# A change to a kernel

A Trainium2 kernel in raw Bass. Each change is traced through the code before it is run; then its result is given, and at the end why.

## The inputs

From the reference program:

~~~python
D_MODEL = 1024
BATCH = 1
SEQ = 512
DEPTH = 1
N_META = 16
SB_BLOCK = 128
PAD = SB_BLOCK - N_META
SB_HEADS = 8
SB_HEAD_DIM = 64
SB_WIDTH = SB_HEADS * SB_HEAD_DIM
DN_HEADS = 8
DN_HEAD_DIM = 64
DN_WIDTH = DN_HEADS * DN_HEAD_DIM
DN_CONV = 4
DN_CHUNK = 64
PEER_HEADS = 8
PEER_N_KEYS = 128
PEER_N_EXPERTS = PEER_N_KEYS * PEER_N_KEYS
PEER_QUERY_DIM = 256
PEER_HALF = PEER_QUERY_DIM // 2
PEER_TOPK = 16
PEER_TOKEN_BLOCK = 256
EPS = 1e-6
IN_SPLITS = [SB_WIDTH, SB_WIDTH, SB_WIDTH, 3 * DN_WIDTH, DN_WIDTH, DN_HEADS, DN_HEADS, D_MODEL, D_MODEL]
IN_COLS = sum(IN_SPLITS)
kernel_name = "hybrid_stickbreak_gdn_peer_block"
_drawn_inputs = setup_inputs
def setup_inputs(seed: int = 0) -> dict:
    key = jax.random.key(seed)
    ks = jax.random.split(key, 20)
    f32 = jnp.float32
    def nrm(k, shape, s):
        return jax.random.normal(k, shape, f32) * s
    dt = jnp.exp(jax.random.uniform(ks[8], (DEPTH, DN_HEADS), f32, np.log(1e-3), np.log(1e-1)))
    return {
        "x": nrm(ks[0], (BATCH, SEQ, D_MODEL), 1.0),
        "meta_tokens": nrm(ks[1], (N_META, D_MODEL), 1.0),
        "norm1_g": 1.0 + nrm(ks[2], (DEPTH, D_MODEL), 0.02),
        "w_in": nrm(ks[3], (DEPTH, D_MODEL, IN_COLS), D_MODEL ** -0.5),
        "sb_q_norm_g": 1.0 + nrm(ks[4], (DEPTH, SB_HEAD_DIM), 0.02),
        "sb_k_norm_g": 1.0 + nrm(ks[5], (DEPTH, SB_HEAD_DIM), 0.02),
        "dn_conv_w": nrm(ks[6], (DEPTH, DN_CONV, 3 * DN_WIDTH), DN_CONV ** -0.5),
        "dn_a_log": jnp.log(jax.random.uniform(ks[7], (DEPTH, DN_HEADS), f32, 1.0, 16.0)),
        "dn_dt_bias": dt + jnp.log(-jnp.expm1(-dt)),
        "dn_out_norm_g": 1.0 + nrm(ks[9], (DEPTH, DN_HEAD_DIM), 0.02),
        "w_sb_out": nrm(ks[10], (DEPTH, SB_WIDTH, D_MODEL), SB_WIDTH ** -0.5),
        "w_dn_out": nrm(ks[11], (DEPTH, DN_WIDTH, D_MODEL), DN_WIDTH ** -0.5),
        "w_o": nrm(ks[12], (DEPTH, D_MODEL, D_MODEL), D_MODEL ** -0.5),
        "norm2_g": 1.0 + nrm(ks[13], (DEPTH, D_MODEL), 0.02),
        "peer_w_q": nrm(ks[14], (DEPTH, D_MODEL, PEER_HEADS * PEER_QUERY_DIM), D_MODEL ** -0.5),
        "peer_sub_keys": nrm(ks[15], (DEPTH, 2, PEER_N_KEYS, PEER_HALF), PEER_HALF ** -0.5),
        "peer_u": nrm(ks[16], (DEPTH, PEER_N_EXPERTS, D_MODEL), D_MODEL ** -0.5),
        "peer_v": nrm(ks[17], (DEPTH, PEER_N_EXPERTS, D_MODEL), 0.5),
    }
def setup_inputs(seed=0):
    import zlib
    import numpy as np
    out = dict(_drawn_inputs(seed))
    spreads = {}
    factors = {'sb_q_norm_g': 4.344, 'sb_k_norm_g': 4.16, 'dn_out_norm_g': 2.833}
    for name, (base, spread) in spreads.items():
        noise = np.random.default_rng([zlib.crc32(name.encode()), seed]).standard_normal(out[name].shape)
        drawn = base * np.exp(spread * noise) if base else spread * noise
        out[name] = __import__('jax').numpy.asarray(drawn.astype(out[name].dtype))
    for name, factor in factors.items():
        out[name] = (out[name] * factor).astype(out[name].dtype)
    return out
~~~

## The kernel

This version passes the check below. Parts that the changes do not touch are left out, as marked.

~~~python
import itertools
import math
from contextlib import ExitStack
import concourse.bass as bass
from concourse import mybir
ALU = mybir.AluOpType
ACT = mybir.ActivationFunctionType
F32 = mybir.dt.float32
F32R = mybir.dt.float32r
F16 = mybir.dt.float16
U32 = mybir.dt.uint32
AX_X = mybir.AxisListType.X
P = 128
D = 1024
DC = D // P
META = 16
SEQ = 512
TOK = META + SEQ
NT = SEQ // P
HEADS = 8
HD = 64
PAIRS = HEADS // 2
# ... lines 23 to 26 left out
LEVELS = 7
def tile_rows(n):
    return META if n == 0 else P
def tile_cols(n):
    return (0, META) if n == 0 else (META + (n - 1) * P, META + n * P)
def both(ap, count):
    p, w = ap.shape
    return ap.rearrange("p (a w) -> p a w", a=1).broadcast_to([p, count, w])
class Turn:
    def __init__(self, eng, sem):
        self.eng, self.sem, self.base, self.count = eng, sem, 0, 0
# ... lines 38 to 40 left out
    def wait(self):
        self.eng.wait_ge(self.sem, self.base + self.count)
# ... lines 43 to 68 left out
PAIR_CHUNKS = ("dq", "dk", "dv", "z", "k", "q")
FIRST = len(PAIR_CHUNKS)
GATES_PER_PAIR = (3, 3, 3, 7)
def chunk_list():
    chunks = [(kind, 0) for kind in PAIR_CHUNKS]
    gate = 0
    for i in range(PAIRS):
        chunks += [("gate", gate + g) for g in range(GATES_PER_PAIR[i])]
        gate += GATES_PER_PAIR[i]
        if i + 1 < PAIRS:
            chunks += [(kind, i + 1) for kind in PAIR_CHUNKS]
    assert gate == GATES
    return chunks
# ... lines 82 to 87 stand in the diff
    return max([b for b in range(j) if set(chunk_banks(b)) & set(chunk_banks(j))], default=None)
ATT = [(e, kb) for e in range(2) for kb in range(NT, -1, -1)]
DIAG = [x for x in ATT if x[1] > 0]
LEVEL_TILES = [(l, n) for l in range(LEVELS) for n in range(NT + 1) if n > 0 or l < 4]
STEP_TILES = [x for x in LEVEL_TILES if x[0] > 0]
# ... lines 93 to 103 left out
class Plan:
    def __init__(self):
        room = [("start", 8), ("sums", 4), ("grow1", 3), ("sums2", 4), ("grow2", 3), ("grow3", 3), ("grow4", 3),
                ("turned", 6)]
        room += [(("kk", n), 2) for n in range(NT + 1)] + [("inverse0", 4)]
        for u, (unit, a) in enumerate(UNITS):
# ... lines 110 to 116 stand in the diff
        j, k, ended = FIRST, 0, {b: -2 for b in range(FIRST)}
        for at, (i, name, count) in enumerate(order):
            if name == "end":
# ... lines 120 to 126 stand in the diff
                k, count = k + n, count - n
                if k == DC:
                    ended[j] = at
                    if j + 2 < len(CHUNKS):
                        self.split.setdefault((i, name), []).append(j + 2)
                    if name == "end":
                        self.take.setdefault((i, name), []).append(j)
                    else:
                        self.take.setdefault(order[at + 1][:2], []).append(j)
# ... lines 136 to 141 stand in the diff
        sb = lambda name, shape, dt=F32: c["sb"](own, name, shape, dt)
        sem = lambda name: own.enter_context(nc.semaphore(name))
        def in_place(name, low_name, shape):
            with ExitStack() as raw:
                whole = c["sb"](raw, name, shape)
            return whole, sb(low_name, shape, F32R)
        c["levels"], c["iota_int"] = sb("levels", [P, LEVELS, P]), sb("iota_int", [P, P], mybir.dt.int32)
        c["conv_w"] = sb("conv_w", [P, 3, PAIRS, 4])
# ... lines 150 to 153 left out
        proj = sb("proj", [P, 4, TOK])
        qz = sb("qz", [P, 2, SEQ])
# ... lines 156 to 166 left out
        os_, zs = sb("o_raw", [P, SEQ]), sb("z_silu", [P, SEQ])
# ... lines 168 to 176 left out
        sq = norm_work[:, 0:4 * TOK].rearrange("p (s t) -> p s t", t=TOK)
        rt = norm_work[:, 4 * TOK:8 * TOK].rearrange("p (s t) -> p s t", t=TOK)
        a_ = norm_work[:, 0:2 * A_COLS].rearrange("p (e t) -> p e t", t=A_COLS)
        conv_work = sb("conv_work", [P, 4 * TOK])
        conv = conv_work[:, 0:3 * TOK].rearrange("p (w t) -> p w t", t=TOK)
        sp_ = conv_work[:, 0:2 * SEQ].rearrange("p (s t) -> p s t", t=SEQ)
        acc = conv_work[:, 2 * SEQ:4 * SEQ].rearrange("p (s t) -> p s t", t=SEQ)
        qn, kn = qz[:, 0, :], proj[:, 0, :]
        act_, act_r = in_place("conv_act", "soft_hi", [P, 3, TOK])
        kq, kq_r = in_place("kq", "later_hi", [P, NT + 1, 2, P])
# ... lines 187 to 189 left out
        egr = sb("exp_g_row", [P, NT + 1, P])
        kbg, ktl, vb = (sb(name, [P, NT + 1, P]) for name in ("kbg", "k_tail", "v_beta"))
        rows_all, rows_r = in_place("rows_all", "soft_lo", [P, 2, 2, TOK])
# ... lines 193 to 196 left out
        mtat = sb("mtat", [P, NT + 1, 2, 2, P])
        mtc, levels_c = sb("mt_blocks", [P, NT + 1, 2, HD]), sb("level_blocks", [P, LEVELS, HD])
        ml = sb("level_mt", [P, 2, NT + 1, 2, HD])
        x0 = sb("inverse", [P, NT + 1, 2, 2, HD])
        xt = sb("inverse_t", [P, NT + 1, 2, P])
        pt = sb("packed_t", [P, NT + 1, 2 * HD])
        yp, ys0 = sb("y", [P, NT + 1, 2, 2, HD // 2]), sb("y_meta", [P, 2, META])
        wt = egr
# ... lines 205 to 207 left out
        bank = own.enter_context(nc.psum_tensor("psB", [P, 8, 512], F32))
        names = """consts_ready levels_set iota_set gain_scaled x_hi x_lo squared square_used sums_ready sums_done
# ... lines 210 to 216 stand in the diff
            z_ready z_scores z_ln z_soft soft_split later_summed later_high later_ready cumulated att_exp att_out masks_ready
            att_stored pair_done o_normed o_final state_blank att_inputs state_decayed""".split()
        S = {name: sem(name) for name in names}
# ... lines 220 to 223 left out
        rows_stored, rows_loaded = c["dma_sem"]("rows_stored"), c["dma_sem"]("rows_loaded")
        gate_stored = [sem(f"gate_stored{s}") for s in range(2)]
        mixed_stored = [sem(f"mixed_stored{s}") for s in range(2)]
        act_steps, dve_steps, pool_steps = sem("act_steps"), sem("dve_steps"), sem("pool_steps")
        block = own.enter_context(nc.Block())
        small = c["small"]
# ... lines 230 to 236 stand in the diff
                   y_copied=len(STEP_TILES), x_products=len(STEP_TILES), x_updated=len(STEP_TILES), wt_ready=1,
                   wt_copied=1, v_new_ready=5, v_new_copied=5, o_ready=1, state_product=4, state_ready=4, o_copied=1,
                   o_squared=1, o_sum=1, o_log=1, o_root=1, z_ready=1, z_scores=10, z_ln=10, z_soft=10,
                   soft_split=10, later_summed=8, later_high=8, later_ready=8, cumulated=10, att_exp=10, att_out=1, att_stored=1,
                   o_normed=1, o_final=1, state_blank=1, att_inputs=1, state_decayed=1)
        inc = lambda ins, name, by=1: ins.then_inc(S[name], by)
        def waiter(eng, i):
            def wait(name, k):
                eng.wait_ge(S[name], i * PER[name] + k)
# ... lines 246 to 268 left out
        def _(sp):
# ... lines 270 to 278 left out
            def store_gate(j):
                g_no = CHUNKS[j][1]
                sp.wait_ge(S["w_taken"], j + 1)
                sp.dma_start(gates_dram[g_no], gate_out[:, g_no % 2, :]).then_inc(gate_stored[g_no % 2], 16)
            def store_mixed(i):
# ... lines 284 to 286 left out
                sp.dma_start(mixed_dram[i + PAIRS], os_[:, :]).then_inc(mixed_stored[1], 16)
            for k in range(DC):
# ... lines 289 to 292 left out
                if k == 0:
                    sp.dma_start(c["small"][:, :], ap["small"]).then_inc(smalls, 16)
                    sp.dma_start(c["conv_w"][:, :, :, :], ap["conv_w"]).then_inc(smalls, 16)
# ... lines 296 to 306 left out
            for s in range(2):
                sp.wait_ge(gate_stored[s], 16 * GATES // 2)
                sp.wait_ge(mixed_stored[s], 16 * PAIRS)
        @block.gpsimd
        def _(pool):
# ... lines 312 to 343 left out
                turn(pool.tensor_copy(levels_c[rows, :, :], c["levels"][rows, :, rows]))
            turn.wait()
            inc(nc.gpsimd.nop(), "levels_set")
            def load_rows(i):
                if i:
                    pool.wait_ge(S["decay_beta"], PER["decay_beta"] * i)
                    pool.wait_ge(S["row_exp"], PER["row_exp"] * i)
                    pool.wait_ge(S["cumulated"], PER["cumulated"] * i)
                source = rows_dram[:, 2 * i:2 * i + 2, :].rearrange("k (a e) t -> a k e t", a=1)
                pool.dma_start(rows_all[:, :, :, :], source.broadcast_to([P, 2, 2, TOK])).then_inc(rows_loaded, 16)
# ... lines 354 to 360 left out
            for i in range(PAIRS):
# ... lines 362 to 368 left out
                def level(l):
                    for n in range(NT + 1):
                        if (l, n) not in LEVEL_TILES:
# ... lines 372 to 378 stand in the diff
                                                    both(levels_c[0:r, l, 0:cols], 2), ALU.mult), "level_ready")
                level(1)
                for unit, a in UNITS:
                    if unit == "level" and a + 1 < LEVELS - 1:
                        level(a + 1)
                    if unit == "soft" and ATT[a][1] > 0:
# ... lines 385 to 388 left out
                        if kb < NT:
                            wait("later_ready", d)
# ... lines 391 to 396 left out
                        elif a == 0:
                            wait("kk_used", NT + 1)
# ... lines 399 to 406 left out
        def _(act):
# ... lines 408 to 430 left out
            turn.then(nc.scalar.activation(rcol[:, :], bank[:, 6, 32:32 + NT + 1], ACT.Ln, bias=c["eps"][:, :],
                                           scale=1.0 / D))
# ... lines 433 to 437 left out
            for t, n in enumerate((1, 2, 3, 4, 0)):
                r = tile_rows(n)
                act.wait_ge(S["v_done"], t + 1)
                inc(nc.scalar.activation(v[0:r, n, 0:MID], bank[0:r, 2 * (t % 3), 0:MID], ACT.Copy,
                                         scale=rcol[0:r, n:n + 1]), "v_first")
# ... lines 443 to 458 left out
            for i in range(PAIRS):
                wait = waiter(act, i)
                split = lambda *name: split_at(act, hi, i, name[0] if len(name) == 1 else name)
                split("start")
                if i:
                    act.wait_ge(S["pair_done"], i)
# ... lines 465 to 510 stand in the diff
                    part = decays[0:r, n, :, 1, 0:r]
# ... lines 512 to 517 stand in the diff
                for n in range(NT + 1):
                    r = tile_rows(n)
# ... lines 520 to 527 left out
                for u, (unit, a) in enumerate(UNITS):
# ... lines 529 to 552 left out
                    elif unit == "z":
# ... lines 554 to 556 left out
                        if a == 0:
                            wait("kk_used", NT + 1)
# ... lines 559 to 575 left out
                for n in range(NT + 1):
                    r = tile_rows(n)
                    wait("v_new_ready", n + 1)
                    inc(nc.scalar.activation(vns[0:r, n, :], bank[0:r, v_bank(n), 0:P], ACT.Copy), "v_new_copied")
                    split("chain", n, 0)
# ... lines 581 to 586 stand in the diff
                wait("o_log", 1)
                inc(nc.scalar.activation(rt[:, 0, 0:SEQ], rt[:, 0, 0:SEQ], ACT.Exp, scale=-0.5), "o_root")
                split("end")
        @block.vector
        def _(dve):
# ... lines 592 to 597 left out
            def take(j):
# ... lines 599 to 613 left out
                else:
                    out = qz[:, 0 if kind == "q" else 1, :]
                    if kind == "z" and i:
                        dve.wait_ge(S["z_ready"], i)
# ... lines 618 to 641 stand in the diff
                dve.wait_ge(S["squared"], k + 1)
                inc(nc.vector.scalar_tensor_tensor(out=xl[:, k, :], in0=x[:, k, :], scalar=c["gains"][:, k:k + 1],
                                                   in1=xh[:, k, :].bitcast(F32), op0=ALU.mult, op1=ALU.subtract), "x_lo")
# ... lines 645 to 677 left out
            inc(nc.vector.scalar_tensor_tensor(out=g, in0=floor[:, :, 8:16], scalar=-1.0, in1=rates, op0=ALU.mult,
                                               op1=ALU.mult), "g_ready")
# ... lines 680 to 686 stand in the diff
            turn.then(nc.vector.tensor_copy(last_g, bank[:, 1, 0:40].rearrange("p (n h) -> p n h", h=HEADS)))
# ... lines 688 to 700 stand in the diff
            for i in range(PAIRS):
                wait = waiter(dve, i)
                def at(*name):
                    name = name[0] if len(name) == 1 else name
                    if name != "end":
                        for j in PLAN.take.get((i, name), ()):
                            take(j)
                        split_at(dve, lo, i, name)
                        return
                    for j in PLAN.take.get((i, name), ()):
                        if j + 2 in PLAN.split.get((i, name), ()):
                            lo(j + 2)
                        take(j)
# ... lines 714 to 720 stand in the diff
                    h = slice(e * HD, (e + 1) * HD)
                    last = nc.vector.tensor_copy(glp[h, :], scalars[h, 5, :, 2 * i + e])
                inc(last, "state_decayed")
                at("sums")
                def grow_rows(n):
                    r = tile_rows(n)
                    for e in range(2):
                        last = nc.vector.tensor_scalar(decays[0:r, n, e, 1, 0:r], rows_all[0:r, 0, e, slice(*tile_cols(n))],
                                                       scalars[0:r, 2, n, 2 * i + e:2 * i + e + 1], 0.0,
                                                       ALU.subtract, ALU.min)
                    inc(last, "decay_arg")
                def beta_decay(n):
                    r = tile_rows(n)
                    wait("decay_exp", n + 1)
                    inc(nc.vector.tensor_tensor(
# ... lines 736 to 761 stand in the diff
                wait("row_exp", 1)
                inc(nc.vector.tensor_tensor(qd[:, 1:, :], kq[:, 1:, 1, :], egr[:, 1:, :], ALU.mult), "qd_ready")
                wait("transposed", 1)
                for out, src, kind in ((kbg, 4, 3), (ktl, 4, 4), (vb, 2, 1)):
                    nc.vector.tensor_tensor(
                        out[:, 1:, :].rearrange("p n (e d) -> p n e d", e=2),
                        bank[:, src, :].rearrange("p (n e d) -> p n e d", e=2, d=HD),
# ... lines 769 to 778 left out
                for n in range(NT + 1):
# ... lines 780 to 782 left out
                    inc(nc.vector.tensor_tensor(
                        mtat[0:r, n, :, 0:w, 0:r],
# ... lines 785 to 804 stand in the diff
                        for n in range(NT + 1):
# ... lines 806 to 826 left out
                    elif unit == "soft":
# ... lines 828 to 830 left out
                        if a >= 2:
                            wait("cumulated", a - 1)
                            wait("later_ready", len([x for x in ATT[:a - 1] if x[1] > 0]))
# ... lines 834 to 845 left out
                    at("unit", u)
                wait("x_updated", len(STEP_TILES))
                for e in range(2):
# ... lines 849 to 854 stand in the diff
                        wait("state_product", n + 1)
                        if n == 0:
                            inc(nc.vector.tensor_copy(state[:, 1, :], bank[:, 3, 0:P]), "state_ready")
                        else:
                            wait("state_ready", n)
# ... lines 860 to 870 stand in the diff
                wait("o_normed", 1)
                wait("z_ready", 1)
                inc(nc.vector.tensor_tensor(os_[:, :], os_[:, :], zs[:, :], ALU.mult), "o_final")
# ... lines 874 to 877 left out
        def _(pe):
            mm = nc.tensor.matmul
# ... lines 880 to 885 stand in the diff
                        pe.wait_ge(S["w_taken"], before + 1)
# ... lines 887 to 944 left out
            for i in range(PAIRS):
                wait = waiter(pe, i)
                half = lambda e: slice(e * HD, (e + 1) * HD)
                def fill(*name):
                    for j, k0, k1 in PLAN.steps.get((i, name[0] if len(name) == 1 else name), ()):
                        for k in range(k0, k1):
                            step(j, k)
                def square_sums(s):
# ... lines 953 to 972 stand in the diff
                    nc.tensor.transpose(bank[:, 4, (n - 1) * P:n * P], kq[:, n, 0, :], c["ident"][:, :])
                    nc.tensor.transpose(bank[:, 2, (n - 1) * P:n * P], act_[:, 2, lo:hi], c["ident"][:, :])
                nc.tensor.transpose(bank[0:META, 5, 0:P], kq[:, 0, 0, 0:META], c["ident"][:, :])
                inc(nc.tensor.transpose(bank[0:META, 5, P:2 * P], act_[:, 2, 0:META], c["ident"][:, :]), "transposed")
                fill("turned")
                wait("kv_ready", 1)
                for n in range(NT + 1):
                    r, w = tile_rows(n), 2 if n else 1
                    if n >= 2:
                        wait("kk_used", n - 1)
# ... lines 983 to 987 left out
                for n in range(NT + 1):
# ... lines 989 to 991 left out
                    wait("xt_ready", n + 1)
# ... lines 993 to 997 left out
                for u, (unit, a) in enumerate(UNITS):
                    tiles = [n for n in range(NT + 1) if (a, n) in STEP_TILES]
                    if unit == "level":
                        for n in tiles:
                            t, r = STEP_TILES.index((a, n)), tile_rows(n)
                            if a < LEVELS - 1:
                                wait("level_ready", MASKED_TILES.index((a, n)) + 1)
                            if a == 1:
                                wait("x_ready", NT + 1)
                            else:
                                wait("x_updated", STEP_TILES.index((a - 1, n)) + 1)
# ... lines 1009 to 1034 left out
                    elif unit == "products":
                        for n in tiles:
# ... lines 1037 to 1041 left out
                            for e in range(2 if n == 0 else 0):
                                blocks = lambda w: made[0:r, (2 * w + e) * r // 2:(2 * w + e + 1) * r // 2].rearrange(
# ... lines 1044 to 1056 left out
                    elif unit == "z":
                        e, kb = ATT[a]
                        r, q0 = tile_rows(kb), first_query(kb)
# ... lines 1060 to 1065 stand in the diff
                                  skip_group_check=True)
                        if kb:
# ... lines 1068 to 1072 left out
                    elif unit == "cum":
# ... lines 1074 to 1080 left out
                        if kb < NT:
                            later = q0 + P if kb else 0
                            wait("later_ready", DIAG.index(ATT[a - 1]) + 1)
# ... lines 1084 to 1116 left out
                for n in range(NT + 1):
# ... lines 1118 to 1138 left out
                    if n:
                        for e in range(2):
                            last = mm(bank[half(e), 1, (n - 1) * P:n * P], vns[:, n, half(e)], mtat[:, n, e, 1, :],
                                      start=False, stop=True, skip_group_check=True)
# ... lines 1143 to 1148 stand in the diff
FEW = P
TILE_DOTS = 25
# ... lines 1151 to 1159 left out
BLOCK = 64
# ... lines 1161 to 1167 left out
HALF_ROWS = KEYS * BLOCK
# ... lines 1169 to 1172 left out
MIX, OUT, QUERY, U, V = 0, DC, 2 * DC, 4 * DC, 4 * DC + KEYS
def back(nc, c, ap, mix_gates, mixed, acts_dram, gates_dram, out):
    R = 4
    N = KEYS
    u_rows, v_dram = ap["peer_u_rows"], ap["peer_v"]
    with ExitStack() as own:
        sb = lambda name, shape, dt=F32: c["sb"](own, name, shape, dt)
        sem = lambda name: own.enter_context(nc.semaphore(name))
        h = sb("h", [P, DC, SEQ])
        xh, xl = sb("x2h", [P, DC, MANY], F32R), sb("x2l", [P, DC, MANY], F32R)
        raw = sb("raw", [P, R, D])
# ... lines 1184 to 1190 left out
        with ExitStack() as two:
# ... lines 1192 to 1194 left out
            sq, sq_sum = c["sb"](two, "h_squares", [P, 2, SEQ]), c["sb"](two, "h_square_sum", [P, SEQ])
# ... lines 1196 to 1214 left out
        at = 0
# ... lines 1216 to 1226 left out
        rows = [shared[:, b * HALF_ROWS:(b + 1) * HALF_ROWS].rearrange("p (j t) -> p j t", t=BLOCK) for b in range(2)]
# ... lines 1228 to 1268 left out
        S = {n: sem("e_" + n) for n in names}
        block = own.enter_context(nc.Block())
        @block.sync
        def _(sp):
            def load(s):
                r = s % R
                place = raw[:, r, :].rearrange("p (c i) -> p c i", i=P)
                if s >= V:
                    source, place = v_dram[chunk_at(s - V)], raw[:, r, :]
# ... lines 1278 to 1283 left out
                sp.dma_start(place, source).then_inc(loaded[r], 16)
# ... lines 1285 to 1290 left out
            def store_rows(b, part):
# ... lines 1292 to 1294 left out
                sp.dma_start(gates_dram[:, b, keys_of, :], rows[b % 2][:, keys_of, :]).then_inc(rows_stored[b % 2], 16)
# ... lines 1296 to 1335 left out
        def _(act):
            def hi(s):
# ... lines 1338 to 1340 left out
                nc.scalar.activation(wh[:, s % R, :], raw[:, s % R, :], ACT.Copy).then_inc(S["hi_done"], 1)
# ... lines 1342 to 1347 left out
            def square(m):
# ... lines 1349 to 1351 left out
                nc.scalar.activation(sq[:, m % 2, :] if m else sq_sum[:, :], h[:, m, :],
                                     ACT.Square).then_inc(S["h_squared"], 1)
                nc.scalar.activation(oh[:, m, :], h[:, m, :], ACT.Copy, scale=gain2(m)).then_inc(S["hg_hi"], 1)
# ... lines 1355 to 1366 left out
            def exponents(i):
                act.wait_ge(S["shifted"], i + 1)
                nc.scalar.activation(picked[:, 2, :], picked[:, 2, :], ACT.Exp).then_inc(S["exped"], 1)
            def move(p):
                b, n = divmod(p, PER_BLOCK)
                for g in range(2):
# ... lines 1373 to 1376 left out
                    nc.scalar.activation(rows[b % 2][:, :, t0:t0 + 4].rearrange("p j t -> p t j"),
                                         ps[:, 4 + g, :].rearrange("p (t j) -> p t j", j=KEYS), ACT.Copy,
                                         scale=1.0 / 4096).then_inc(S["gates_moved"], 1)
# ... lines 1380 to 1403 left out
            nc.scalar.activation(rstd[:, :], ps[:, 0, :], ACT.Ln, bias=c["eps"][:, :],
                                 scale=1.0 / D).then_inc(S["root_log"], 1)
            act.wait_ge(S["root_log"], 1)
            nc.scalar.activation(rstd[:, :], rstd[:, :], ACT.Exp, scale=-0.5).then_inc(S["rooted"], 1)
# ... lines 1408 to 1436 left out
        def _(pool):
# ... lines 1438 to 1444 left out
            def low(s):
                pool.wait_ge(S["lo_done"], s)
                pool.wait_ge(S["hi_done"], s + 1)
                nc.gpsimd.tensor_tensor(wl[:, s % R, :], raw[:, s % R, :], wh[:, s % R, :].bitcast(F32),
                                        ALU.subtract).then_inc(S["lo_done"], 1)
# ... lines 1450 to 1455 left out
            for m in range(DC):
                if m >= 2:
                    pool.wait_ge(S["h_ready"], m - 1)
                pool.dma_start(x[:, m % 2, :], ap["xT"][m][:, META:]).then_inc(x_loaded[m % 2], 16)
# ... lines 1460 to 1476 left out
        def _(dve):
            v = nc.vector
            def low(s):
                dve.wait_ge(S["hi_done"], s + 1)
                v.tensor_tensor(wl[:, s % R, :], raw[:, s % R, :], wh[:, s % R, :].bitcast(F32),
                                ALU.subtract).then_inc(S["lo_done"], 1)
            def mixed_row(k):
                dve.wait_ge(S["mixed_hi"], k + 1)
                v.tensor_tensor(ol[:, k, :], mixer_out[:, k, :], oh[:, k, :].bitcast(F32),
                                ALU.subtract).then_inc(S["mixed_lo"], 1)
            def mix_row(m):
                dve.wait_ge(S["mix_hi"], m + 1)
                v.tensor_tensor(ml_[:, m, :], parts[:, m % 2, 0, :], mh_[:, m, :].bitcast(F32),
                                ALU.subtract).then_inc(S["mix_lo"], 1)
            def gate(m):
# ... lines 1492 to 1497 left out
                v.tensor_tensor(parts[:, m % 2, 0, :], parts[:, m % 2, 0, :], parts[:, m % 2, 1, :],
                                ALU.add).then_inc(S["mix_ready"], 1)
            def residual(m):
                dve.wait_ge(S["chunk_used"], OUT + m + 1)
                dve.wait_ge(x_loaded[m % 2], 16 * (m // 2 + 1))
                v.tensor_tensor(h[:, m, :], x[:, m % 2, :], ps[:, 4 + m % 2, :], ALU.add).then_inc(S["h_ready"], 1)
# ... lines 1504 to 1507 left out
                v.scalar_tensor_tensor(out=ol[:, m, :], in0=h[:, m, :], scalar=gain2(m), in1=oh[:, m, :].bitcast(F32),
                                       op0=ALU.mult, op1=ALU.subtract).then_inc(S["hg_lo"], 1)
            def sum_squares(m):
# ... lines 1511 to 1513 left out
                v.tensor_tensor(sq_sum[:, :], sq_sum[:, :], sq[:, m % 2, :], ALU.add).then_inc(S["h_summed"], 1)
# ... lines 1515 to 1520 left out
            def norm_low(k):
                dve.wait_ge(S["x_hi"], k + 1)
                v.tensor_tensor(xl[:, k, :], normed[:, k % 2, FEW:], xh[:, k, :].bitcast(F32),
                                ALU.subtract).then_inc(S["x_lo"], 1)
# ... lines 1525 to 1536 left out
            count = 0
            def step(last):
# ... lines 1539 to 1541 left out
                dve.wait_ge(S["route_steps"], count)
# ... lines 1543 to 1815 left out
            def turn(i):
                pe.wait_ge(S["picked_ready"], i + 1)
                if i >= 2:
                    pe.wait_ge(S["taken"], i - 1)
                for k in range(3):
                    last = nc.tensor.transpose(ps[:, TURN_BANK, k * P:(k + 1) * P], picked[:, k, :], c["ident"][:, :])
                last.then_inc(S["turned"], 1)
# ... lines 1823 to 1851 left out
                        nc.tensor.matmul(ps[:, m, 0:FEW], few_y[:, m * P:(m + 1) * P], c["ident"][:, :], start=False,
                                         stop=True, skip_group_check=True).then_inc(S["y_done"], 1)
# ... lines 1854 to 1898 left out
def layouts(inputs):
# ... lines 1900 to 1902 left out
    def chunks(m):
        rows, cols = m.shape
# ... lines 1905 to 1939 left out
~~~

## The check

Each version is built for the chip and then run in the instruction-level simulator with its race detector on. The run must end, and the outputs must be finite and agree with the reference within bounds. A version can fail by a data race, a semaphore race, a deadlock, NaN or inf, wrong values, a read of memory that it has not written, or a refusal by the build. The simulator fills memory that was never written with NaN and refuses most reads of bytes that still belong to an earlier tile.

## Change 1, to the kernel above

~~~diff
--- before.py
+++ after.py
@@ -82,6 +82,8 @@
 CHUNKS = chunk_list()
 def chunk_banks(j):
     if CHUNKS[j][0] in PROJ_ROWS:
+        if j >= FIRST and CHUNKS[j][0] == "dq":
+            return (0, 1)
         return (4, 5) if j < FIRST and j % 2 else (6, 7)
     return (6 + j % 2,)
 def last_in_banks(j):
@@ -110,7 +112,7 @@
             room += [(("level", a), 2)] if unit == "level" else []
             room += [(("unit", u), 1 if unit == "cum" and UNITS[u + 1][0] == "z" else 0)]
         room += [("wt", 4)]
-        room += [(("chain", n, s), 4) for n in range(NT + 1) for s in range(2)] + [("end", 4)]
+        room += [(("chain", n, s), 4) for n in range(NT + 1) for s in range(2)] + [("onorm", 2), ("end", 4)]
         self.steps, self.split, self.take = {}, {}, {}
         quota = [FIRST + sum(GATES_PER_PAIR[:i + 1]) + FIRST * min(i + 1, PAIRS - 1) for i in range(PAIRS)]
         order = [(i, name, count) for i in range(PAIRS) for name, count in room]
@@ -120,7 +122,8 @@
                 count = 8 * len(CHUNKS)
             while count and j < quota[i]:
                 before = last_in_banks(j)
-                if k == 0 and ended[before] + 2 > at and not (name == "end" and ended[before] + 1 == at):
+                if k == 0 and before is not None and ended[before] + 2 > at and not (
+                        name == "end" and ended[before] + 1 == at):
                     break
                 n = min(count, DC - k)
                 self.steps.setdefault((i, name), []).append((j, k, k + n))
@@ -136,6 +139,8 @@
                     j, k = j + 1, 0
             assert name != "end" or j == quota[i], (i, j, quota[i])
         self.pair_of_end = {b: order[at][0] if at >= 0 else -1 for b, at in ended.items()}
+META_BANK = {1: 5, 3: 4}
+CONVOLVED_AT = {"wt": (0, 6), 0: (6, 7), 1: (7, 9), 2: (9, 11), 3: (11, 12)}
 PLAN = Plan()
 def front(nc, c, ap, gates_dram, mixed_dram, rows_dram):
     with ExitStack() as own:
@@ -210,7 +215,7 @@
             norm_logs norm_roots v_hi v_lo v_done v_first v_second ba_shifted ba_soft g_ready G_done G_taken tail_args
             exps_done scalars_done rate_done
             w_hi w_lo w_used w_taken
-            convolved silued squares norm_sums logs roots qk_ready transposed
+            convolved silued squares blocks_ready norm_sums logs roots qk_ready transposed
             kv_ready rows_turned rows_copied decay_arg decay_beta row_exp decay_exp decay_masked kk kk_used
             first_level qd_ready level_ready xt_ready x_transposed x_ready y_ready y_copied x_products x_updated wt_ready
             wt_copied v_new_ready v_new_copied o_ready state_product state_ready o_copied o_squared o_sum o_log o_root
@@ -230,7 +235,7 @@
         gq, gk, gdn = small[:, 16:17], small[:, 17:18], small[:, 18:19]
         a_log, dt_bias = small[:, 0:8], small[:, 8:16]
         g, beta, G, neg_beta_exp, tail, last_g = (scalars[:, k, :, :] for k in range(6))
-        PER = dict(convolved=3, silued=3, squares=4, norm_sums=4, logs=4, roots=4,
+        PER = dict(convolved=3, blocks_ready=5, silued=3, squares=4, norm_sums=4, logs=4, roots=4,
                    qk_ready=1, transposed=1, kv_ready=1, decay_arg=5, decay_beta=5,
                    row_exp=1, decay_exp=5, decay_masked=5, kk=5, kk_used=5, first_level=5, qd_ready=1,
                    level_ready=len(MASKED_TILES), xt_ready=5, x_transposed=5, x_ready=5, y_ready=len(STEP_TILES),
@@ -372,7 +377,7 @@
                             continue
                         r = tile_rows(n)
                         cols = min(r, HD)
-                        wait("xt_ready", n + 1)
+                        wait("blocks_ready", n + 1)
                         if l >= 3:
                             wait("y_ready", STEP_TILES.index((l - 2, n)) + 1)
                         inc(nc.gpsimd.tensor_tensor(ml[0:r, l % 2, n, :, 0:cols], mtc[0:r, n, :, 0:cols],
@@ -465,46 +470,37 @@
                 chunk_of = lambda kind: CHUNKS.index((kind, i)) + 1
                 def logs(s):
                     wait("norm_sums", s + 1)
-                    scale = 1.0 / HD if s < 2 else 1.0
+                    scale = 1.0 if s < 2 else 1.0 / HD
                     last = nc.scalar.activation(rt[:, s, META:], bank[:, s, :], ACT.Ln, bias=c["eps"][:, :], scale=scale)
                     if s % 2:
-                        at = META * (s // 2)
-                        last = nc.scalar.activation(rt[:, s, 0:META], bank[:, 5, at:at + META], ACT.Ln,
+                        last = nc.scalar.activation(rt[:, s, 0:META], bank[:, META_BANK[s], 0:META], ACT.Ln,
                                                     bias=c["eps"][:, :], scale=scale)
                     inc(last, "logs")
                 def inverse_root(s):
                     lo = 0 if s % 2 else META
                     wait("logs", s + 1)
                     inc(nc.scalar.activation(rt[:, s, lo:], rt[:, s, lo:], ACT.Exp, scale=-0.5), "roots")
+                for w in range(3):
+                    wait("convolved", w + 1)
+                    inc(nc.scalar.activation(act_[:, w, :], conv[:, w, :], ACT.Silu), "silued")
+                act.wait_ge(S["w_taken"], chunk_of("z"))
+                inc(nc.scalar.activation(zs[:, :], qz[:, 1, :], ACT.Silu), "z_ready")
+                nc.scalar.preload_act_table_set("natural_log_exp_and_others")
+                wait("silued", 2)
+                for w in range(2):
+                    inc(nc.scalar.activation(sq[:, w, :], act_[:, w, :], ACT.Square), "squares")
                 act.wait_ge(S["w_taken"], chunk_of("q"))
-                inc(nc.scalar.activation(sq[:, 0, META:], qz[:, 0, :], ACT.Square), "squares")
-                inc(nc.scalar.activation(sq[:, 1, :], proj[:, 0, :], ACT.Square), "squares")
+                inc(nc.scalar.activation(sq[:, 2, META:], qz[:, 0, :], ACT.Square), "squares")
+                inc(nc.scalar.activation(sq[:, 3, :], proj[:, 0, :], ACT.Square), "squares")
+                split("sums")
+                split("grow1")
                 logs(0)
                 logs(1)
                 inverse_root(0)
                 inverse_root(1)
-                split("sums")
-                for w in range(3):
-                    wait("convolved", w + 1)
-                    inc(nc.scalar.activation(act_[:, w, :], conv[:, w, :], ACT.Silu), "silued")
-                wait("silued", 2)
-                for w in range(2):
-                    inc(nc.scalar.activation(sq[:, 2 + w, :], act_[:, w, :], ACT.Square), "squares")
-                act.wait_ge(S["w_taken"], chunk_of("z"))
-                inc(nc.scalar.activation(zs[:, :], qz[:, 1, :], ACT.Silu), "z_ready")
-                nc.scalar.preload_act_table_set("natural_log_exp_and_others")
-                split("grow1")
                 logs(2)
                 logs(3)
-                inverse_root(2)
-                inverse_root(3)
                 split("sums2")
-                act.wait_ge(rows_loaded, 16 * (i + 1))
-                for e in range(2):
-                    h = slice(e * HD, (e + 1) * HD)
-                    last = nc.scalar.activation(egr[h, 1:, :], rows_all[h, 0, e, META:].rearrange("p (n t) -> p n t", t=P),
-                                                ACT.Exp)
-                inc(last, "row_exp")
                 for n in range(NT + 1):
                     r = tile_rows(n)
                     wait("decay_arg", n + 1)
@@ -512,6 +508,14 @@
                     inc(nc.scalar.activation(part, part, ACT.Exp), "decay_exp")
                     if n >= 2:
                         split(f"grow{n}")
+                act.wait_ge(rows_loaded, 16 * (i + 1))
+                for e in range(2):
+                    h = slice(e * HD, (e + 1) * HD)
+                    last = nc.scalar.activation(egr[h, 1:, :], rows_all[h, 0, e, META:].rearrange("p (n t) -> p n t", t=P),
+                                                ACT.Exp)
+                inc(last, "row_exp")
+                inverse_root(2)
+                inverse_root(3)
                 split("turned")
                 for n in range(NT + 1):
                     split("kk", n)
@@ -581,6 +585,7 @@
                     split("chain", n, 1)
                 wait("o_copied", 1)
                 inc(nc.scalar.activation(sq[:, 0, 0:SEQ], os_[:, :], ACT.Square), "o_squared")
+                split("onorm")
                 wait("o_sum", 1)
                 inc(nc.scalar.activation(rt[:, 0, 0:SEQ], bank[:, 3, :], ACT.Ln, bias=c["eps"][:, :],
                                          scale=1.0 / HD), "o_log")
@@ -618,24 +623,26 @@
                     if kind == "q" and i:
                         dve.wait_ge(S["z_scores"], 10 * i)
                 inc(nc.vector.tensor_tensor(out, bank[:, banks[0], :], rstd[:, META:], ALU.mult), "w_taken")
-            def convolve(i, ws):
-                done = {}
-                for j in range(3, -1, -1):
-                    for w in ws:
-                        raw, s = proj[:, w + 1, :], 3 - j
-                        tap = c["conv_w"][:, w, i, j:j + 1]
-                        if s == 0:
-                            dve.wait_ge(S["w_taken"], CHUNKS.index((("dq", "dk", "dv")[w], i)) + 1)
-                            turn(nc.vector.tensor_scalar(conv[:, w, :], raw, tap, None, ALU.mult))
-                        else:
-                            dve.wait_ge(dve_steps, done[w])
-                            last = nc.vector.scalar_tensor_tensor(out=conv[:, w, s:], in0=raw[:, 0:TOK - s], scalar=tap,
-                                                                  in1=conv[:, w, s:], op0=ALU.mult, op1=ALU.add)
-                            if j == 0:
-                                inc(last, "convolved")
-                            else:
-                                turn(last)
-                        done[w] = turn.count
+            tap_done = {}
+            def convolve_tap(i, s, w):
+                raw, j = proj[:, w + 1, :], 3 - s
+                tap = c["conv_w"][:, w, i, j:j + 1]
+                if s == 0:
+                    dve.wait_ge(S["w_taken"], CHUNKS.index((("dq", "dk", "dv")[w], i)) + 1)
+                    turn(nc.vector.tensor_scalar(conv[:, w, :], raw, tap, None, ALU.mult))
+                else:
+                    dve.wait_ge(dve_steps, tap_done[w])
+                    last = nc.vector.scalar_tensor_tensor(out=conv[:, w, s:], in0=raw[:, 0:TOK - s], scalar=tap,
+                                                          in1=conv[:, w, s:], op0=ALU.mult, op1=ALU.add)
+                    if j == 0:
+                        inc(last, "convolved")
+                    else:
+                        turn(last)
+                tap_done[w] = turn.count
+            def convolve_next(i, place):
+                if i + 1 < PAIRS and place in CONVOLVED_AT:
+                    for k in range(*CONVOLVED_AT[place]):
+                        convolve_tap(i + 1, k // 3, k % 3)
             dve.wait_ge(smalls, 48)
             for k in range(DC):
                 dve.wait_ge(S["x_hi"], k + 1)
@@ -680,7 +687,8 @@
             lo(2)
             dve.wait_ge(S["norm_roots"], 2)
             take(0)
-            convolve(0, [0])
+            for s in range(4):
+                convolve_tap(0, s, 0)
             lo(3)
             dve.wait_ge(S["G_done"], 1)
             turn(nc.vector.tensor_copy(G, bank[:, 0, 0:40].rearrange("p (n h) -> p n h", h=HEADS)))
@@ -688,13 +696,15 @@
             turn.then(nc.vector.tensor_tensor(tail, last_g, G, ALU.subtract))
             inc(nc.vector.tensor_scalar(tail, tail, 0.0, None, ALU.min), "tail_args")
             take(1)
-            convolve(0, [1])
+            for s in range(4):
+                convolve_tap(0, s, 1)
             dve.wait_ge(S["exps_done"], 1)
             inc(nc.vector.scalar_tensor_tensor(out=neg_beta_exp, in0=exp_g[:, :, :], scalar=-1.0, in1=beta, op0=ALU.mult,
                                                op1=ALU.mult), "scalars_done")
             lo(4)
             take(2)
-            convolve(0, [2])
+            for s in range(4):
+                convolve_tap(0, s, 2)
             for j in range(3, FIRST):
                 lo(j + 2)
                 take(j)
@@ -714,7 +724,6 @@
                 at("start")
                 if i:
                     dve.wait_ge(S["pair_done"], i)
-                    convolve(i, [0, 1, 2])
                 else:
                     dve.wait_ge(S["scalars_done"], 1)
                 for e in range(2):
@@ -736,26 +745,19 @@
                         decays[0:r, n, :, 0, 0:r], rows_all[0:r, 1, :, slice(*tile_cols(n))],
                         decays[0:r, n, :, 1, 0:r], ALU.mult), "decay_beta")
                 dve.wait_ge(rows_loaded, 16 * (i + 1))
-                grow_rows(0)
-                grow_rows(1)
+                for n in range(NT + 1):
+                    grow_rows(n)
                 at("grow1")
-                dve.wait_ge(S["w_taken"], CHUNKS.index(("q", i)) + 1)
                 wait("roots", 2)
-                nc.vector.scalar_tensor_tensor(out=qn, in0=qn, scalar=gq, in1=rt[:, 0, META:], op0=ALU.mult,
-                                               op1=ALU.mult)
-                inc(nc.vector.scalar_tensor_tensor(out=kn, in0=kn, scalar=gk, in1=rt[:, 1, :], op0=ALU.mult,
-                                                   op1=ALU.mult), "att_inputs")
-                wait("roots", 4)
                 tiles = lambda t: t.rearrange("p (n c) -> p n c", c=P)
                 nc.vector.scalar_tensor_tensor(out=kq[:, 1:, 1, :], in0=tiles(act_[:, 0, META:]), scalar=HD ** -0.5,
-                                               in1=tiles(rt[:, 2, META:]), op0=ALU.mult, op1=ALU.mult)
-                nc.vector.tensor_tensor(kq[:, 1:, 0, :], tiles(act_[:, 1, META:]), tiles(rt[:, 3, META:]), ALU.mult)
-                inc(nc.vector.tensor_tensor(kq[:, 0, 0, 0:META], act_[:, 1, 0:META], rt[:, 3, 0:META], ALU.mult),
+                                               in1=tiles(rt[:, 0, META:]), op0=ALU.mult, op1=ALU.mult)
+                nc.vector.tensor_tensor(kq[:, 1:, 0, :], tiles(act_[:, 1, META:]), tiles(rt[:, 1, META:]), ALU.mult)
+                inc(nc.vector.tensor_tensor(kq[:, 0, 0, 0:META], act_[:, 1, 0:META], rt[:, 1, 0:META], ALU.mult),
                     "qk_ready")
                 at("sums2")
                 for n in range(2, NT + 1):
                     beta_decay(n - 2)
-                    grow_rows(n)
                     at(f"grow{n}")
                 beta_decay(NT - 1)
                 beta_decay(NT)
@@ -785,20 +787,29 @@
                         bank[0:r, kk_bank(n):kk_bank(n) + 2, 0:w * r].rearrange("p e (w c) -> p e w c", w=w),
                         decays[0:r, n, :, 0:w, 0:r], ALU.mult), "kk_used")
                     at("kk", n)
+                for n in range(NT + 2):
+                    if n <= NT:
+                        r = tile_rows(n)
+                        wait("kk_used", n + 1)
+                        if n == 0 and i == 0:
+                            dve.wait_ge(S["levels_set"], 1)
+                        inc(nc.vector.tensor_tensor(xt[0:r, n, :, 0:r], mtat[0:r, n, :, 0, 0:r],
+                                                    both(c["levels"][0:r, 0, 0:r], 2), ALU.mult), "first_level")
+                    if n >= 1:
+                        r = tile_rows(n - 1)
+                        wait("first_level", n)
+                        inc(nc.vector.tensor_tensor(xt[0:r, n - 1, :, 0:r], both(c["ident"][0:r, 0:r], 2),
+                                                    xt[0:r, n - 1, :, 0:r], ALU.subtract), "xt_ready")
+                dve.wait_ge(S["w_taken"], CHUNKS.index(("q", i)) + 1)
+                wait("roots", 4)
+                nc.vector.scalar_tensor_tensor(out=qn, in0=qn, scalar=gq, in1=rt[:, 2, META:], op0=ALU.mult,
+                                               op1=ALU.mult)
+                inc(nc.vector.scalar_tensor_tensor(out=kn, in0=kn, scalar=gk, in1=rt[:, 3, :], op0=ALU.mult,
+                                                   op1=ALU.mult), "att_inputs")
                 for n in range(NT + 1):
-                    r = tile_rows(n)
-                    wait("kk_used", n + 1)
                     for rows in halves if n else [slice(0, META)]:
-                        nc.vector.tensor_copy(mtc[rows, n, :, 0:rows.stop - rows.start], mtat[rows, n, :, 0, rows])
-                    if n == 0 and i == 0:
-                        dve.wait_ge(S["levels_set"], 1)
-                    inc(nc.vector.tensor_tensor(xt[0:r, n, :, 0:r], mtat[0:r, n, :, 0, 0:r],
-                                                both(c["levels"][0:r, 0, 0:r], 2), ALU.mult), "first_level")
-                for n in range(NT + 1):
-                    r = tile_rows(n)
-                    wait("first_level", n + 1)
-                    inc(nc.vector.tensor_tensor(xt[0:r, n, :, 0:r], both(c["ident"][0:r, 0:r], 2),
-                                                xt[0:r, n, :, 0:r], ALU.subtract), "xt_ready")
+                        last = nc.vector.tensor_copy(mtc[rows, n, :, 0:rows.stop - rows.start], mtat[rows, n, :, 0, rows])
+                    inc(last, "blocks_ready")
                 at("inverse0")
                 for u, (unit, a) in enumerate(UNITS):
                     if unit == "products":
@@ -849,6 +860,8 @@
                     last = nc.vector.memset(bank[e * HD:(e + 1) * HD, 3, (1 - e) * HD:(2 - e) * HD], 0.0)
                 inc(last, "state_blank")
                 at("wt")
+                wait("later_ready", len(DIAG))
+                convolve_next(i, "wt")
                 for n in range(NT + 1):
                     at("chain", n, 0)
                     if n < NT:
@@ -860,11 +873,13 @@
                             inc(nc.vector.scalar_tensor_tensor(out=state[:, n + 1, :], in0=state[:, n, :],
                                                                scalar=glp[:, n:n + 1], in1=bank[:, 3, 0:P], op0=ALU.mult,
                                                                op1=ALU.add), "state_ready")
+                    convolve_next(i, n)
                     at("chain", n, 1)
                 wait("o_ready", 1)
                 if i:
                     dve.wait_ge(mixed_stored[1], 16 * i)
                 inc(nc.vector.tensor_copy(os_[:, :], bank[:, 1, :]), "o_copied")
+                at("onorm")
                 wait("o_root", 1)
                 inc(nc.vector.scalar_tensor_tensor(out=os_[:, :], in0=os_[:, :], scalar=gdn, in1=rt[:, 0, 0:SEQ],
                                                    op0=ALU.mult, op1=ALU.mult), "o_normed")
@@ -880,6 +895,8 @@
             def step(j, k):
                 r, banks = j % FRONT_RING, chunk_banks(j)
                 if k == 0:
+                    if j >= FIRST and CHUNKS[j][0] == "dq":
+                        pe.wait_ge(S["logs"], PER["logs"] * (CHUNKS[j][1] - 1) + 2)
                     pe.wait_ge(S["w_lo"], j + 1)
                     before = last_in_banks(j)
                     if before is not None:
@@ -953,20 +970,18 @@
                     wait("squares", s + 1)
                     last = mm(bank[:, s, :], c["blocks"][:, :], sq[:, s, META:], start=True, stop=True)
                     if s % 2:
-                        at = META * (s // 2)
-                        last = mm(bank[:, 5, at:at + META], c["blocks"][:, :], sq[:, s, 0:META], start=True, stop=True)
+                        last = mm(bank[:, META_BANK[s], 0:META], c["blocks"][:, :], sq[:, s, 0:META], start=True, stop=True)
                     inc(last, "norm_sums")
                 fill("start")
-                square_sums(0)
-                square_sums(1)
+                for s in range(4):
+                    square_sums(s)
                 fill("sums")
                 fill("grow1")
-                square_sums(2)
-                square_sums(3)
                 fill("sums2")
                 for n in range(2, NT + 1):
                     fill(f"grow{n}")
                 wait("qk_ready", 1)
+                wait("logs", 4)
                 wait("silued", 3)
                 for n in range(1, NT + 1):
                     lo, hi = tile_cols(n)
@@ -1060,6 +1075,8 @@
                         lo, hi = tile_cols(kb)
                         if a == 0:
                             wait("att_inputs", 1)
+                            if i + 1 < PAIRS:
+                                pe.wait_ge(S["w_taken"], CHUNKS.index(("dq", i + 1)) + 1)
                         if a >= 2:
                             wait("att_exp", a - 1)
                         last = mm(bank[0:r, a % 2, q0:], kn[half(e), lo:hi], qn[half(e), q0:], start=True, stop=False,
@@ -1143,6 +1160,7 @@
                         if n == NT:
                             inc(last, "o_ready")
                     fill("chain", n, 1)
+                fill("onorm")
                 wait("o_squared", 1)
                 inc(mm(bank[:, 3, :], c["blocks"][:, :], sq[:, 0, 0:SEQ], start=True, stop=True), "o_sum")
                 fill("end")
~~~

### Trace

1. Hunks in order.
- `chunk_banks`: "dq" of pairs 1 to 3 moves to PSUM banks 0,1.
- Plan: adds an "onorm" place with room 2, and accepts `before is None`.
- `META_BANK` and `CONVOLVED_AT` are new. `blocks_ready` is a new semaphore, 5 per pair.
- Pool `level` waits on `blocks_ready`.
- ACT: Silu first, squares reordered (slots 0,1 = dq/dk, slots 2,3 = q/k), `row_exp` after the decays, roots 3 and 4 late.
- DVE: the convolution is cut into taps, and those of pair i+1 run in pair i's "wt" and chain. All `grow_rows` come early, `att_inputs` moves late, and the `mtc` copies move last.
- PE: extra waits for dq, four square sums in a row, `wait("logs", 4)`, a dq wait before z 0, and `fill("onorm")`.

2. Is `before` None where it is used? In pair 1 dq is j=9. Chunks 0..5 use (6,7), (4,5) or bank 7, and gates use 6/7, so `before` is None and both Plan and `if before is not None` accept it. For j=18 `before` is 9.

3. Plan for pair 0 by hand. start: j=6, 8 steps. sums 4, grow1 3 and one step of sums2 end j=7. j=8 takes sums2 3, grow2 3, grow3 2, and ends at place 5. dq starts in grow3 with 1 step, then grow4 3, turned 4, ending at place 7. dk starts at 7 (5+2 is not above 7) and ends at kk2, place 10. kk3 is blocked. dv starts at kk4 and has 6 of 8 steps after inverse0. It ends at the next level room, so it is taken before "wt".

4. Is dq's store into banks 0,1 ordered after the norm sums? The new wait is `PER["logs"] * (CHUNKS[j][1] - 1) + 2`. For pair 1 that is 2, and for pair 3 it is 10, exactly logs(0) and logs(1) of the pair in progress. ACT issues them after `split("grow1")`, and PE reaches dq only in grow3. There is no cycle: their `norm_sums` were issued before the sums fill.

5. Is dq read before z reuses banks 0,1? DVE takes j=9 at place kk 0. PE waits `w_taken >= CHUNKS.index(("dq", i + 1)) + 1` = 10 before z 0. The body of `kk_bank` is left out, so whether kk avoids 0,1 is not settled here. Bank 1's later user, the chain output, follows that wait.

6. Norm meta columns: s=1 goes to bank 5 and s=3 to bank 4. Transposes then write 4, 2 and 5 after `wait("qk_ready", 1)`, `wait("logs", 4)`. The s=2 sums in bank 2 are read by logs(2), which that wait covers. In pair 0, chunks 1 and 3 are the odd ones before FIRST; chunk 1 used (4,5), and it was taken before `squares`. Closed.

7. Scale swap: the attention q/k squares are now slots 2,3 with `1.0 / HD`, and dq/dk are slots 0,1 with 1.0. DVE reads rt 0,1 for kq and rt 2,3 for qn,kn. Slots 0 and 2 have no meta columns, and dq and q read only `META:`. The META part of `sq[:, 0, :]` is written but unused. All roots start at META for even s and 0 for odd s. Values match.

8. Does DVE wait for something behind itself? `roots` 2 needs `squares`, which need `silued` and w_taken of q. Pair i+1's taps end in pair i's chain, so `convolved` reaches 3(i+1)+3 without help from pair i+1. For pair 0 the taps run in the prologue. `CONVOLVED_AT` covers 0..6, 6..7, 7..9, 9..11, 11..12: all 12 taps, once each, s=0 first for every w. Each later tap waits `tap_done[w]`, so the same-engine read after write is ordered, which the Trainium skill's VectorE page requires.

9. conv_work is shared with `sp_` and `acc`. The taps overwrite columns 0..1583 while attention could still be reading. `wait("later_ready", len(DIAG))` waits for 8, all of the pair's later sums. The final split of sp_ comes earlier in DVE's own stream, which alone does not order the taps' overwrite behind it. The full readers are in left-out lines. act_, the soft_hi alias, is not written early, because Silu stays after `pair_done`.

10. decays: `grow_rows` for all n precede `beta_decay`, and the exponential waits `decay_arg` n+1. The counts stay 5. `row_exp` is produced before roots 3,4, and DVE waits for it after `beta_decay`. rows_all is loaded once per pair. No cycle: ACT's decay loop needs only `decay_arg`, which DVE issues before `at("grow1")`, apart from what the splits in the loop wait for.

11. `blocks_ready`: one increment per n, on the last copy. Pool's first trip waits 5i+1, its last 5i+5. For tiles with two halves, only the second copy carries the increment; the copies are on one strict-FIFO engine. mtat is ready through `wait("kk_used", n + 1)` in the xt loop. Since levels_set is waited at n=0, the level masks are present. In the staggered xt loop n runs 0..5: trip 1 waits `first_level` 1, trip 5 waits 5. The subtraction follows its producer.

12. Can the faster plan put a take too early? After inverse0, 46 of 72 steps are used. The rooms in the units are 12 from levels (six times 2) plus at most 9 from `cum` followed by `z`. k ends at step 64, near the 18th of at most 21 rooms. q ends at step 72, so it falls at "wt" or later, and its `z_scores` wait of 10(i+1) is met. Formerly 40 steps were used there, so k ended at "wt". k's take overwrites `kn = proj[:, 0, :]`, which z reads. If its unseen guard asks for all ten scores while a soft unit DVE must issue still lies behind the take, DVE and PE stop. The order of UNITS and the guard are left out. A take after the last cum before z 9 would be harmless. This stays open.

13. "onorm": each of PE, ACT and DVE names the place, and it precedes `o_sum` and `o_root`. PE's fill waits for splits and takes, not for `o_sum` or `o_root`. The final o_sum still writes bank 3, which no chunk uses. The count 2 is bounded by the quota, and the assert applies at "end".

14. Weighing. The printed semaphores, counts, scales and bank reuse close. The riskiest new access is dq in banks 0,1 during a running pair, closed before by the logs wait and behind by the dq wait at z 0. The strongest remaining danger is step 12, a hang from k's earlier take, with kk's bank choice next. Neither is shown by a printed line, so a pass is forecast with limited confidence.

Verdict before the run: it passes the check (chance of passing: 56 in 100).

### Result

The version failed with a data race.

~~~text
RaceCondition: Single-core race (core 0)
READ(kq) without proper synchronization with prior op WRITE(kq) which is DVE instruction #84, but this READ is only synchronized with DVE instructions through #83.
Prior Instruction I-2274 : DVE TensorScalarPtr wait:S[roots]>=2 out=[dt.float32@kq_set+384:[[1280, 128], [256, 4], [1, 128]]] in=[dt.float32@conv_act_set+16:[[1584, 128], [1, 512]], 0.125, dt.float32@norm_work_set+2128:[[4224, 128], [1, 512]]] op0=AluOpType.mult reverse0=False op1=AluOpType.mult reverse1=False apply_transpose=False is_tensor_scalar_addr=False is_scalar_tensor_tensor=True is_tensor_tensor_scan=False negate_second_output=False 
Current Instruction I-2297 : DVE TensorTensor wait:S[row_exp]>=1 out=[dt.float32@q_decayed_set+128:[[640, 128], [1, 512]]] in=[dt.float32@kq_set+384:[[1280, 128], [256, 4], [1, 128]], dt.float32@exp_g_row_set+128:[[640, 128], [1, 512]]] op=AluOpType.mult  update:S[qd_ready]++1
~~~

## Trying a fix

I-2274, DVE instruction #84, is the first kq write: factor 0.125, rt slot 0. I-2297, the qd_ready product, reads those columns on the same engine, with DVE known complete only through #83. Its row_exp wait vouches for rows_loaded and ACT's earlier work, not for #84. Before the change, grow_rows(2) to grow_rows(4) followed the kq writes; their decay_arg increments went to ACT, and beta_decay's decay_exp waits brought that order back to DVE. The change issues every grow_rows before the kq writes, so decay_exp no longer covers them. Program order does not replace completion. The product needs qk_ready, which the third kq write raises and PE already uses for all three. Waiting there keeps the early rows. The printed xt and mtc reads have their own kk_used and first_level waits.

~~~diff
--- before.py
+++ after.py
@@ -762,4 +762,5 @@
                 beta_decay(NT - 1)
                 beta_decay(NT)
+                wait("qk_ready", 1)
                 wait("row_exp", 1)
                 inc(nc.vector.tensor_tensor(qd[:, 1:, :], kq[:, 1:, 1, :], egr[:, 1:, :], ALU.mult), "qd_ready")
~~~

The product now starts after the third kq write has signalled, which also covers #84. qk_ready rises once per pair and PER holds 1, so the target is i + 1; its producer is earlier in the same DVE stream, so no cycle or count is added. The remaining risk is a second fault hidden by this stop: the early k take in step 12, kk's unprinted banks beside dq, or the taps over sp_ and acc. Chance of passing: 62 in 100.

The patched version passed the check.

The run confirms that the new wait closes the reported pair and that no second fault stood behind it in this check; the patched version was not run on a chip. Neither k's earlier take nor the bank sharing failed there.

The patch cures the fault. It gives up no part of the change: all `grow_rows` stay early. DVE only waits for its own `kq` writes before the `qd` multiply. One sentence of the try needs a correction: the `mtc` copies have no wait of their own. The `kk_used` waits of the `xt` loop, earlier in the same DVE stream, cover their reads of `mtat`.

## Why change 1 failed

A read after a write on the same DVE needs a completion edge: issue order and the per-op DRAIN emitted after every DVE op do not supply one. The rule is on the Trainium skill's VectorE page, and the race detector applies it here. Before the change, the edge was the round trip through ACT that started at the late `grow_rows`.

The same page reports that one intervening DVE op removed the stale read in its measurement. Two further writes and five `beta_decay` multiplies intervene here, so harm on a chip is unlikely (not run). The edge is still owed.

The trace in hindsight. Step 10 missed the fault. It noted "`grow_rows` for all n precede `beta_decay`", then checked only counts and cycles: "No cycle: ACT's decay loop needs only `decay_arg`". It did not ask what ordering the moved increments carried.

Following the waits before `inc(nc.vector.tensor_tensor(qd[:, 1:, :], kq[:, 1:, 1, :]` back to their producers would have shown the gap. `decay_exp` leads to `decay_arg`, now raised before the writes. `row_exp` follows that on ACT. `roots` 2 comes before the write. `qk_ready` is awaited by PE, but DVE waits `transposed` only after the multiply.

Step 7 checked the values of `kq` but not its DVE reader. Step 8 applied the same-engine rule to the convolution taps alone. Step 14 then claimed that the printed semaphores close, which was false. The dangers ranked there, k's take and kk's banks, are not what the message reports, and the patched version passes with both left as they were.

Step 6 also miscounted: chunk 5 is odd and before `FIRST` too. By step 2 it uses bank 7, so this does not touch what step 6 concluded about banks 4 and 5.

To carry over. When a change reorders writes, increments or waits, check that every same-engine read after write still has an edge from the write's completion to the read. A round trip through another engine supplies it only if the increment that starts the trip comes with the write or after it.
